# A change to a kernel

A Trainium2 kernel in raw Bass. Each change is traced through the code before it is run; then its result is given, and at the end why.

## The inputs

From the reference program:

~~~python
D_MODEL = 1024
BATCH = 1
SEQ = 256
DEPTH = 2
GRID_W = 64
CTX_LEN = 256
HEAD_DIM = 64
Q_BLOCK = 128
ROPE_THETA = 10000.0
EPS = 1e-6
N_MOD = 6
POOL_GROUPS = 4
POOL_WINDOWS = (2, 4, 8, 16)
POOL_GROUP_DIM = 64
POOL_WIDTH = POOL_GROUPS * POOL_GROUP_DIM
DIFF_HEADS = 6
DIFF_V_DIM = 2 * HEAD_DIM
DIFF_QK_WIDTH = DIFF_HEADS * 2 * HEAD_DIM
DIFF_WIDTH = DIFF_HEADS * DIFF_V_DIM
EVEN_IN_SIZES = (POOL_WIDTH, DIFF_QK_WIDTH, DIFF_QK_WIDTH, DIFF_WIDTH)
EVEN_OUT = POOL_WIDTH + DIFF_WIDTH
GQA_HEADS = 8
GQA_KV_HEADS = 2
GQA_REP = GQA_HEADS // GQA_KV_HEADS
NA_HEADS = 8
NA_WIN_ROWS = 8
NA_WIN_COLS = 16
ODD_IN_SIZES = (GQA_HEADS * HEAD_DIM, GQA_KV_HEADS * HEAD_DIM, GQA_KV_HEADS * HEAD_DIM,
                NA_HEADS * HEAD_DIM, NA_HEADS * HEAD_DIM, NA_HEADS * HEAD_DIM)
ODD_OUT = (GQA_HEADS + NA_HEADS) * HEAD_DIM
PEER_HEADS = 8
PEER_N_KEYS = 128
PEER_N_EXPERTS = PEER_N_KEYS * PEER_N_KEYS
PEER_KEY_DIM = 128
PEER_TOPK = 16
PEER_BLOCK = 128
~~~

The reference program's inputs, by name, type and shape:

~~~text
x: float32 [1, 256, 1024]
c: float32 [1, 1024]
ctx: float32 [1, 256, 1024]
c_ctx: float32 [1024]
l0_ada_w: float32 [1024, 6144]
l0_ada_b: float32 [6144]
l0_norm1: float32 [1024]
l0_norm2: float32 [1024]
l0_w_in: float32 [1024, 2560]
l0_w_out: float32 [1024, 1024]
l0_pool_w: float32 [4, 64, 64]
l0_pool_scale: float32 [256]
l0_diff_qnorm: float32 [64]
l0_diff_knorm: float32 [64]
l0_lambda_q1: float32 [64]
l0_lambda_k1: float32 [64]
l0_lambda_q2: float32 [64]
l0_lambda_k2: float32 [64]
l0_diff_subln: float32 [128]
l0_peer_wq: float32 [1024, 2048]
l0_peer_keys: float32 [8, 2, 128, 128]
l0_peer_u: float32 [16384, 1024]
l0_peer_v: float32 [16384, 1024]
l1_ada_w: float32 [1024, 6144]
l1_ada_b: float32 [6144]
l1_norm1: float32 [1024]
l1_norm2: float32 [1024]
l1_w_in: float32 [1024, 2304]
l1_w_out: float32 [1024, 1024]
l1_gqa_qnorm: float32 [64]
l1_gqa_knorm: float32 [64]
l1_na_qnorm: float32 [64]
l1_na_knorm: float32 [64]
l1_na_rpb: float32 [8, 15, 31]
l1_peer_wq: float32 [1024, 2048]
l1_peer_keys: float32 [8, 2, 128, 128]
l1_peer_u: float32 [16384, 1024]
l1_peer_v: float32 [16384, 1024]
~~~

## The kernel

This version passes the check below. Parts that the changes do not touch are left out, as marked.

~~~python
from contextlib import ExitStack
import numpy as np
import concourse.bass as bass
from concourse import mybir
F32 = mybir.dt.float32
F32R = mybir.dt.float32r
U32 = mybir.dt.uint32
ALU = mybir.AluOpType
ACT = mybir.ActivationFunctionType
AX_X = mybir.AxisListType.X
ds = bass.ds
P = 128
D = 1024
KT = D // P
NCTX, NLAT = 256, 256
NT = NCTX + NLAT
HD = 64
EPS = 1e-6
LAM_INIT = 0.2
HEADS = 8
KEYS = 128
TOPK = 16
NEG = -3.0e38
CW = 256
CHUNK = KT * CW
RAW = 4
ADA_CH = 6 * D // CW
IN_CH = (10, 9)
OUT_CH = D // CW
# ... lines 30 to 45 stand in the diff
SMALL, _at = {}, 0
for _n, _w in SMALL_SIZES:
    SMALL[_n] = (_at, _at + _w)
# ... lines 49 to 53 left out
A_CS, A_TMP, A_POOLM = 11264, 11776, 15872
A_QJ, A_KEYS, A_REP, A_CAND, A_CREP, A_EQ = 0, 1024, 3072, 3584, 4608, 5632
A_SMALL, A_IDXG, A_IDXT = 7680, 8704, 10240
A_WCH, A_ONEHOT, A_CUR = 0, 11776, 13824
A_WG, A_GE, A_PT, A_ACC = 0, 4096, 5120, 14336
# ... lines 59 to 70 left out
for _l in range(2):
# ... lines 72 to 75 left out
        for _w, _j in _units:
# ... lines 77 to 85 left out
class Steps:
    def __init__(self, sem):
        self.sem, self.n = sem, 0
    def inc(self):
        self.n += 1
        return self.sem, 1
    def restart(self):
        self.n = 0
def backbone(nc, xT, small, stream, poolm, cs, bias, keys, out):
    with ExitStack() as ctx:
        def sb(name, shape, dt=F32):
            return ctx.enter_context(nc.sbuf_tensor(name, shape, dt))
        sems = {}
        def sem(name):
            if name not in sems:
                sems[name] = ctx.enter_context(nc.semaphore(name))
            return sems[name]
        wdram = nc.dram_tensor("gate_matrix", (P, NT // TL, KEYS, TL), F32, kind="Internal").ap()
        x = sb("x", [P, KT, NT])
        h_hi = sb("h_hi", [P, KT, NT], F32R)
        h_lo = sb("h_lo", [P, KT, NT], F32R)
        raw = sb("raw", [P, RAW, CHUNK])
        w_hi = sb("w_hi", [P, 2, CHUNK], F32R)
        w_lo = sb("w_lo", [P, 2, CHUNK], F32R)
        p_hi = sb("p_hi", [P, 4, NT], F32R)
        p_lo = sb("p_lo", [P, 4, NT], F32R)
        sm = sb("sm", [P, SMALL_W])
        mod = sb("mod", [P, 2, 48, 2])
        gainmod = sb("gainmod", [P, 4, KT, 2])
# ... lines 115 to 120 stand in the diff
        bank = [ctx.enter_context(nc.psum_tensor(f"bank{i}", [P, 512], F32)) for i in range(8)]
        def view(at, *shape):
            n = int(np.prod(shape))
# ... lines 124 to 129 left out
        def small_of(name, a=0, b=None):
            lo, hi = SMALL[name]
            return sm[:, lo + a:(hi if b is None else lo + b)]
        ident, blockones, rotT, iota, ones = (small_of(n) for n in ("ident", "blockones", "rotT", "iota", "ones"))
        c_in = small_of("c").rearrange("p (a s) -> p a s", s=2)
        rw = [raw[:, s, :].rearrange("p (k n) -> p k n", k=KT) for s in range(RAW)]
        wsplit = [(w_hi[:, s, :], w_lo[:, s, :]) for s in range(2)]
        wk = [tuple(w.rearrange("p (k n) -> p k n", k=KT) for w in pair) for pair in wsplit]
        tmp = [view(A_TMP + 512 * i, 512) for i in range(8)]
        sq, qg, std = tmp[0:2], tmp[2:4], tmp[4:6]
# ... lines 140 to 146 left out
        STREAMS = ((0, NCTX, NT), (1, 0, NCTX))
        def streams(c0):
            return [s for s in STREAMS if s[1] >= c0]
        def first_col(l, peer):
# ... lines 151 to 158 stand in the diff
        def split_lo(dve, m, i=0, per=0):
            dve.wait_ge(sem("hi_done"), i * per + (m + 1))
            dve.tensor_tensor(w_lo[:, m % 2, :], raw[:, N_OF_M[m] % RAW, :], w_hi[:, m % 2, :],
                              ALU.subtract).then_inc(sem("lo_done"), 1)
        def split_ready(pe, m, i=0, per=0):
            pe.wait_ge(sem("lo_done"), i * per + (m + 1))
        def mm3(pe, dst, pairs):
            last = None
            for k, ((ah, al), (bh, bl)) in enumerate(pairs):
                pe.matmul(dst, ah, bh, start=(k == 0), stop=False)
# ... lines 169 to 177 stand in the diff
            return y_pool[:, kt, :] if kt < 2 else q_of[0][:, kt - 2, :]
        def attention_units(l):
            if l == 0:
                return [(h, c, NT if c >= NCTX else NCTX, h, (P * h,), None)
                        for h in range(6) for c in (NCTX, NCTX + P, 0, P)]
# ... lines 183 to 191 stand in the diff
            def raw_free(n, i=0, per=0):
                what, l, j = KIND[n - RAW]
                if what == "ada":
                    sp.wait_ge(sem("ada_used"), i * per + (ADA_CH * l + j + 1))
                else:
                    sp.wait_ge(sem("lo_done"), i * per + (M0[what, l] + j + 1))
            def load(n, i=0, per=0):
                if n >= RAW:
                    raw_free(n, i, per)
# ... lines 201 to 219 stand in the diff
                for n in range(n0, n0 + RAW):
                    load(n)
                with sp.Fori(0, tokens // (2 * TL)) as i:
                    for c in range(2):
                        sp.wait_ge(sem(f"w_evac{l}"), i * 16 + (4 + 8 * c + 8))
                        sp.dma_start(wdram[:, ds(i * 2 + c, 1)].rearrange("p a b c -> p (a b c)"),
                                     view(A_WCH + 4096 * c, 4096)).then_inc(sem(f"w_out{l}_{c}"), 16)
                load(n0 + RAW)
                for c in range(2):
                    sp.wait_ge(sem(f"w_out{l}_{c}"), 16 + 16 * (tokens // (2 * TL)))
# ... lines 230 to 236 left out
                with sp.Fori(0, GROUPS // 4 - 1) as i:
                    for half in range(2):
                        for k in range(4):
                            load(n0 + RAW + 1 + 4 * half + k, i, 8)
                        sp.wait_ge(sem(f"pm_done{l}"), i * 8 + (2 + 4 * half + 4))
# ... lines 242 to 244 left out
            peer(0)
            for n in range(N0["in", 1], N0["peer", 1]):
                load(n)
            peer(1)
            sp.wait_ge(sem("x_done"), 2)
            sp.dma_start(out, x[:, :, NCTX:NT]).then_inc(sem("out_done"), 16)
# ... lines 251 to 279 stand in the diff
                    kind, rope, _, lat = tiles[j]
                    g, b, c0 = 13 * l + j - l, j % 2, NCTX if lat else 0
                    pe.wait_ge(sem("post_sq"), g + 1)
                    if j >= 2:
                        pe.wait_ge(sem("post_std"), g - 1)
                    pe.matmul(bank[2 + b][:, c0:NT], blockones, sq[b][:, c0:NT], start=True,
# ... lines 286 to 291 left out
                for c in range(IN_CH[l]):
                    m = m0 + c
                    split_ready(pe, m)
                    for what, j in UNITS[l, c]:
                        if what == "t":
                            g = 13 * l + j - l
# ... lines 298 to 304 stand in the diff
                        else:
                            _, col, width, _, _ = vunits[j]
                            if j == 0:
                                heads_stats(nt - 1)
# ... lines 309 to 338 left out
            def attention(l):
# ... lines 340 to 353 left out
                def turn(u):
# ... lines 355 to 358 left out
                    for i in range(1 + l):
                        for kb in range(nk // P):
                            dst = bank[4 + (u % 2 if l == 0 else i)][:, kb * P:kb * P + P]
# ... lines 362 to 384 left out
            def subln():
                for h in range(6):
# ... lines 387 to 389 left out
                    pe.matmul(bank[h % 2][:], ones, sq[h % 2], start=True, stop=True).then_inc(sem("sub_ss"), 1)
# ... lines 391 to 402 left out
            def choose(l):
                c0 = first_col(l, True)
                tokens = NT - c0
                m0, qj = M0["wq", l], view(A_QJ, 2, NT)
                kv = view(A_KEYS, 16, KEYS)
# ... lines 408 to 413 stand in the diff
                            split_ready(pe, m0 + j // 2, i, 4)
                        pe.wait_ge(sem(f"qj_done{l}"), i * 8 + (j + 1))
                        last = feature_tile(pe, bank[j % 2][:, 0:tokens], (m0 + j // 2) % 2, P * (j % 2), c0)
                        last.then_inc(sem("split_used" if j % 2 else f"qj_in{l}"), 1)
                    def score(j):
                        pe.wait_ge(sem(f"qj_done{l}"), i * 8 + (j + 3))
                        pe.wait_ge(sem(f"sc_free{l}"), i * 8 + (j + 1))
                        for tt in range(tokens // P):
                            last = pe.matmul(bank[2 + j % 2][:, tt * P:tt * P + P], qj[:, j % 2, tt * P:tt * P + P],
                                             kv[:, ds(i * 8 + j, 1), :].rearrange("p a b -> p (a b)"),
                                             start=True, stop=True)
                        last.then_inc(sem(f"sc_done{l}"), 1)
                    query(0)
# ... lines 427 to 432 stand in the diff
                idxg = view(A_IDXG, 3, 4, P)
                pe.wait_ge(sem("chosen"), l + 1)
                for a in range(3):
                    for tt in range(ntt):
                        last = pe.transpose(bank[4 + a][:, tt * P:tt * P + P], idxg[:, a, tt, :], ident)
                    last.then_inc(sem("choices_turned"), 1)
            def build(l):
                tokens = NT - first_col(l, True)
                oh = view(A_ONEHOT, 4, 4, P)
                pe.sem_inc(sem(f"w_done{l}"), 2)
# ... lines 443 to 450 left out
            def experts(l):
                c0 = first_col(l, True)
                T = NT - c0
                m0 = M0["peer", l]
# ... lines 455 to 462 left out
                def down(m, g, i, mi):
                    split_ready(pe, m, mi, 8)
                    pe.wait_ge(sem(f"plo_done{l}"), i * 8 + (2 * g + 2 + 2))
                    hi, lo = wsplit[m % 2]
# ... lines 467 to 479 left out
                for g in range(4):
                    if g < 3:
                        up(m0 + 1 + 2 * g, g + 1, r, r)
                        down(m0 + 2 + 2 * g, g, r, r)
                    else:
                        down(m0 + PEER_CH - 1, 3, r, 0)
# ... lines 486 to 494 stand in the diff
                attention(l)
                if l == 0:
                    subln()
# ... lines 498 to 514 stand in the diff
                    if q % 2:
                        act.wait_ge(sem("out_evac"), KT * l + kt + 1)
                    elif q == 2:
# ... lines 518 to 535 stand in the diff
                def deviation(j):
                    kind, _, _, lat = tiles[j]
                    g, b, c0 = 13 * l + j - l, j % 2, NCTX if lat else 0
# ... lines 539 to 541 left out
                    act.activation(std[b][:, c0:NT], bank[2 + b][:, c0:NT], ACT.Sqrt, bias=eps64 if kind == "q" else eps1,
                                   scale=1.0 if kind == "q" else 1.0 / HD).then_inc(sem("post_std"), 1)
                for c in range(IN_CH[l]):
                    split_hi(act, M0["in", l] + c + 1)
                    for what, j in UNITS[l, c]:
                        if what == "t":
# ... lines 548 to 553 left out
                            act.activation(sq[b][:, c0:NT], bank[b][:, c0:NT], ACT.Square).then_inc(sem("post_sq"), 1)
# ... lines 555 to 557 left out
                            act.activation(qg[b][:, c0:NT], bank[b][:, c0:NT], ACT.Identity,
                                           scale=small_of("gain", gain, gain + 1)).then_inc(sem("post_qg"), 1)
                            if j >= 1:
                                deviation(j - 1)
                        else:
# ... lines 563 to 565 left out
                            for tt in range(4):
                                done, count = DONE[l, "v", j, tt]
                                act.wait_ge(sem(done), count)
                                dst = u_tok if is_pool else v_of[l]
                                act.activation(dst[:, tt, at:at + width], bank[6 + tt % 2][:, 0:width],
                                               ACT.Copy).then_inc(sem("v_evac"), 1)
            def pool():
# ... lines 573 to 575 left out
                for pr in range(2):
                    act.wait_ge(sem("pool_y"), pr + 1)
                    act.activation(y_pool[:, pr, :], bank[4 + pr][:], ACT.Identity,
                                   scale=small_of("pscale", pr, pr + 1)).then_inc(sem("pool_evac"), 1)
            def attention(l):
                units, base = attention_units(l), 24 * l
                act.wait_ge(sem("post_done"), 12 + 13 * l)
                def exps(u):
                    nk, st = units[u][2], stats[:, u % 2, :]
                    if u >= 2:
                        act.wait_ge(sem("turned"), base + u - 1)
                    for i in range(2):
                        act.wait_ge(sem("max_done"), 2 * (base + u) + i + 1)
                        act.activation(tmp[2 * (u % 2) + i][:, 0:nk], bank[2 * (u % 2) + i][:, 0:nk], ACT.Exp,
                                       bias=st[:, i:i + 1], accum_out=st[:, 2 + i:3 + i]).then_inc(sem("exp_done"), 1)
# ... lines 591 to 604 left out
            def subln():
# ... lines 606 to 612 left out
                for h in range(6):
                    if h >= 2:
                        act.wait_ge(sem("sub_ss"), h - 1)
                    act.activation(sq[h % 2], q_of[0][:, h, :], ACT.Square).then_inc(sem("sub_sq"), 1)
# ... lines 617 to 619 left out
            def mixed(l):
                c0 = first_col(l, True)
                for kt in range(KT):
# ... lines 623 to 629 left out
                    act.activation(h_hi[:, kt, c0:NT], mixer_out(l, kt), ACT.Copy).then_inc(sem("yhi"), 1)
            def project_out(l):
                for c in range(OUT_CH - 1):
                    split_hi(act, M0["out", l] + c + 1)
            def choose(l):
# ... lines 635 to 645 stand in the diff
                                act.wait_ge(sem("split_used"), i * 4 + (m0 + h + 1))
                            else:
                                act.wait_ge(sem(f"qj_in{l}"), i * 4 + (h + 1))
# ... lines 649 to 654 stand in the diff
                           .then_inc(sem(f"gexp_done{l}"), 1)
            def turn_choices(l):
                tokens = NT - first_col(l, True)
# ... lines 658 to 662 left out
            def build(l):
                tokens = NT - first_col(l, True)
                act.sem_inc(sem(f"w_evac{l}"), 4)
                for c in range(2):
                    act.sem_inc(sem(f"w_out{l}_{c}"), 16)
# ... lines 668 to 677 left out
            def experts(l):
                T = NT - first_col(l, True)
                m0 = M0["peer", l]
                ge, pt = view(A_GE, 2, NT), view(A_PT, 2, NT)
                act.sem_inc(sem(f"ge_done{l}"), 4)
                def gelu(e, i):
                    if e % 2:
                        act.wait_ge(sem("split_used"), i * 8 + (m0 + max(e - 2, 0) + 1))
# ... lines 686 to 690 left out
                    act.wait_ge(sem("split_used"), i * 8 + (m0 - 1 + 2 * (e // 2)))
                    act.activation(p_hi[:, e % 4, 0:T], pt[:, e % 2, 0:T], ACT.Copy).then_inc(sem(f"phi_done{l}"), 1)
# ... lines 693 to 708 left out
                if l == 0:
                    split_hi(act, M0["in", 1])
            act.wait_ge(sem("small_in"), 16)
# ... lines 712 to 720 stand in the diff
                    pool()
                attention(l)
                if l == 0:
# ... lines 724 to 729 stand in the diff
                build(l)
                experts(l)
        @block.vector
        def _(dve):
# ... lines 734 to 767 stand in the diff
            def project(l):
                tiles, vunits = TILES[l], VUNITS[l]
                nt = len(tiles)
                dve.wait_ge(sem(f"cs_in{l}"), 16)
                def finish(j):
                    kind, rope, _, lat = tiles[j]
                    g, b, c0 = 13 * l + j - l, j % 2, NCTX if lat else 0
                    slot = sum(t[0] == kind for t in tiles[:j])
                    dst = (q_of if kind == "q" else k_of)[l][:, slot, :]
                    dlat = dst[:, 0:NLAT] if lat and l == 1 else dst[:, NCTX:NT]
                    dve.wait_ge(sem("post_std"), g + 1)
                    dve.reciprocal(std[b][:, c0:NT], std[b][:, c0:NT]).then_inc(*st.inc())
                    dve.wait_ge(sem("post_rot"), g + 1)
                    if rope:
                        dve.tensor_tensor(t1[b], qg[b][:, NCTX:NT], cos_sin[:, 0, :], ALU.mult).then_inc(*st.inc())
                        dve.tensor_tensor(t2[b], bank[4 + b][:, 0:NLAT], cos_sin[:, 1, :], ALU.mult).then_inc(*st.inc())
                        settle()
                        dve.tensor_tensor(t1[b], t1[b], t2[b], ALU.add).then_inc(*st.inc())
# ... lines 786 to 788 left out
                        dve.tensor_tensor(dlat, t1[b], std[b][:, NCTX:NT], ALU.mult).then_inc(sem("post_done"), 1)
                    else:
                        settle()
                        width = NT - c0
                        dve.tensor_tensor(dst[:, 0:width], qg[b][:, c0:NT], std[b][:, c0:NT],
                                          ALU.mult).then_inc(sem("post_done"), 1)
# ... lines 795 to 878 left out
            def choose(l):
                tokens = NT - first_col(l, True)
                ntt = tokens // P
                m0 = M0["wq", l]
# ... lines 883 to 893 left out
                def top16(src, again, vals, idxs, after_reads=None):
                    for tt in range(ntt):
                        dve.max(vals(tt)[:, 0:8], src(tt)).then_inc(*ts.inc())
                    dve.wait_ge(ts.sem, ts.n)
                    for tt in range(ntt):
                        dve.max_index(idxs(tt)[:, 0:8], vals(tt)[:, 0:8], src(tt)).then_inc(*ts.inc())
                        dve.match_replace(again(tt), vals(tt)[:, 0:8], src(tt), NEG).then_inc(*ts.inc())
                    dve.wait_ge(ts.sem, ts.n)
                    for tt in range(ntt):
                        last = dve.max(vals(tt)[:, 8:16], again(tt)).then_inc(*ts.inc())
                    if after_reads is not None:
                        dve.tensor_copy(gate[:], ones[:, 0:1]).then_inc(after_reads, 1)
                    dve.wait_ge(ts.sem, ts.n)
# ... lines 907 to 912 stand in the diff
                    split_lo(dve, m0, i, 4)
                    for h in range(4):
                        if h < 3:
                            split_lo(dve, m0 + h + 1, i, 4)
# ... lines 917 to 923 left out
                        dve.tensor_tensor(cand[:, 0:ntt, :].rearrange("p t (a b) -> p t a b", a=TOPK),
# ... lines 925 to 927 left out
                                          .broadcast_to([P, ntt, TOPK, TOPK]), ALU.add).then_inc(*ts.inc())
# ... lines 929 to 932 left out
                        dve.tensor_tensor(gd, tv[:, 0:ntt, :], tv[:, 0:ntt, 0:1].broadcast_to([P, ntt, TOPK]),
                                          ALU.subtract).then_inc(sem(f"gd_done{l}"), 1)
                        tpf = tp[:, 0:ntt, :].rearrange("p t k -> p (t k)")
                        dve.tensor_scalar(pab[0][:, 0:ntt * TOPK], tpf, 4, None, ALU.logical_shift_right).then_inc(*ts.inc())
                        dve.tensor_scalar(pab[1][:, 0:ntt * TOPK], tpf, 15, None, ALU.bitwise_and).then_inc(*ts.inc())
                        dve.wait_ge(ts.sem, ts.n)
                        for a in range(2):
                            dve.tensor_tensor(eq[a], pab[a][:, 0:ntt * TOPK].rearrange("p (k a) -> p k a", a=1)
                                              .broadcast_to([P, ntt * TOPK, TOPK]),
                                              iota[:, 0:TOPK].rearrange("p (k a) -> p k a", k=1)
                                              .broadcast_to([P, ntt * TOPK, TOPK]), ALU.is_equal).then_inc(*ts.inc())
                        dve.wait_ge(ts.sem, ts.n)
                        for a in range(2):
                            e4 = eq[a].rearrange("p (t k) a -> p t k a", t=ntt)
                            dve.tensor_tensor(e4, e4, si[:, 0:ntt, a, :].rearrange("p t (k a) -> p t k a", k=1)
                                              .broadcast_to([P, ntt, TOPK, TOPK]), ALU.mult).then_inc(*ts.inc())
                        dve.wait_ge(ts.sem, ts.n)
                        col = ds(i * 64 + TOPK * h, TOPK)
                        for a in range(2):
                            dve.tensor_reduce(idxg[:, a, 0:ntt, col], eq[a].rearrange("p (t k) a -> p t k a", t=ntt),
                                              AX_X, ALU.add).then_inc(*ts.inc())
                        dve.wait_ge(sem(f"gexp_done{l}"), i * 4 + (h + 1))
                        dve.tensor_reduce(gsum[:, 0:ntt], gd, AX_X, ALU.add).then_inc(*ts.inc())
                        dve.wait_ge(ts.sem, ts.n)
                        dve.reciprocal(gsum[:, 0:ntt], gsum[:, 0:ntt]).then_inc(*ts.inc())
                        dve.wait_ge(ts.sem, ts.n)
                        dve.tensor_tensor(idxg[:, 2, 0:ntt, col], gd,
# ... lines 960 to 965 stand in the diff
                idxt, cur = view(A_IDXT, 3, NT), view(A_CUR, 3, 2 * TL)
                oh = view(A_ONEHOT, 4, 4, P)
                dve.wait_ge(sem("choices_evac"), 3 * (l + 1))
                bs = sem(f"cur_done{l}")
                dve.sem_inc(sem(f"onehots{l}"), 1)
                with dve.Fori(0, tokens // (2 * TL)) as i:
                    dve.wait_ge(sem(f"onehots{l}"), i * 16 + 1)
                    dve.tensor_copy(cur, idxt[:, :, ds(i * (2 * TL), 2 * TL)]).then_inc(bs, 1)
# ... lines 974 to 982 left out
            def experts(l):
                c0 = first_col(l, True)
                T = NT - c0
                m0, acc = M0["peer", l], view(A_ACC, KT, NT)
                done = sem(f"acc_done{l}")
                dve.memset(acc, 0.0).then_inc(done, 4)
                def add(g, i, dts, m):
# ... lines 990 to 1019 left out
            lam = small_of("lam")
            dve.tensor_tensor(lamv[0:HD, 0:2], lam[0:HD, 0:2], lam[0:HD, 2:4], ALU.mult).then_inc(sem("lam_prod"), 1)
            dve.tensor_scalar(sub8[:], small_of("subln"), 1.0 - LAM_INIT, None, ALU.mult).then_inc(*st.inc())
            dve.wait_ge(sem("lam_exp"), 1)
# ... lines 1024 to 1033 stand in the diff
                if l == 0:
# ... lines 1035 to 1044 stand in the diff
        def _(pool):
            def load_keys(l):
                pool.wait_ge(sem("ylo"), KT * (l + 1))
                pool.dma_start(view(A_KEYS, 2048), keys[l]).then_inc(sem(f"keys_in{l}"), 16)
            def experts(l):
                T = NT - first_col(l, True)
                ntc = T // TL
                ge, pt = view(A_GE, 2, NT), view(A_PT, 2, NT)
                pool.sem_inc(sem(f"pm_done{l}"), 2)
                pool.sem_inc(sem(f"plo_done{l}"), 2)
                def gated(e, i, wr):
# ... lines 1056 to 1061 left out
                    pool.tensor_tensor(pt[:, e % 2, 0:T].rearrange("p (a b) -> p a b", b=TL),
                                       ge[:, e % 2, 0:T].rearrange("p (a b) -> p a b", b=TL), wg,
                                       ALU.mult).then_inc(sem(f"pm_done{l}"), 1)
                    pool.wait_ge(sem(f"phi_done{l}"), i * 8 + (e + 1))
                    pool.tensor_tensor(p_lo[:, e % 4, 0:T], pt[:, e % 2, 0:T], p_hi[:, e % 4, 0:T],
                                       ALU.subtract).then_inc(sem(f"plo_done{l}"), 1)
# ... lines 1068 to 1078 left out
def constants():
    f = np.float32
    ident = np.eye(P, dtype=f)
# ... lines 1082 to 1095 left out
    for g, win in enumerate((2, 4, 8, 16)):
        for i in range(256):
            lo, hi = max(i - win // 2, 0), min(i + win // 2, 256)
# ... lines 1099 to 1106 left out
    return dict(ident=ident, blockones=blockones, rotT=rot.T, iota=iota, ones=np.ones((P, P), f), namask=namask,
                eps=eps), cs, poolm
def chunks_of(w):
    n = w.shape[1] // CW
    return w.reshape(KT, P, n, CW).transpose(2, 1, 0, 3).reshape(n, P, CHUNK)
# ... lines 1112 to 1114 left out
def lay_out(a):
    f = np.float32
    cols = lambda v: np.asarray(v).reshape(-1, P).T
    parts = []
    for what, l, _ in PARTS:
# ... lines 1120 to 1122 left out
        elif what == "in":
# ... lines 1124 to 1126 left out
            else:
                cq, ck, cv, nq, nk, nv = np.split(w, [512, 640, 768, 1280, 1792], 1)
                w = np.concatenate([pair_heads(cq, 1), nq, ck, nk, cv, nv], 1)
            parts.append(chunks_of(w))
        elif what == "out":
            w = g("w_out")
            if l == 1:
# ... lines 1134 to 1140 stand in the diff
            order = np.empty((PEER_CH, P, CHUNK), f)
            order[0] = u[0]
            order[1:PEER_CH - 1:2] = u[1:]
            order[2:PEER_CH - 1:2] = v[:-1]
            order[PEER_CH - 1] = v[-1]
# ... lines 1146 to 1148 left out
    xT = np.ascontiguousarray(x.T.reshape(KT, P, NT).transpose(1, 0, 2))
# ... lines 1150 to 1156 left out
    fields = dict(
        consts,
        c=c2.reshape(KT, P, 2).transpose(1, 0, 2).reshape(P, KT * 2),
        ada_b=np.concatenate([cols(a["l0_ada_b"]), cols(a["l1_ada_b"])], 1),
        norm=np.concatenate([cols(a[n]) for n in ("l0_norm1", "l0_norm2", "l1_norm1", "l1_norm2")], 1),
# ... lines 1162 to 1173 left out
    bias = rpb.reshape(8, 2, P, 256).transpose(2, 0, 1, 3).reshape(P, 4096)
    return dict(xT=xT, small=small, stream=stream, poolm=poolm, cs=cs, bias=np.ascontiguousarray(bias),
                keys=np.ascontiguousarray(keys))
# ... lines 1177 to 1187 left out
~~~

## The check

Each version is built for the chip and then run in the instruction-level simulator with its race detector on. The run must end, and the outputs must be finite and agree with the reference within bounds. A version can fail by a data race, a semaphore race, a deadlock, NaN or inf, wrong values, a read of memory that it has not written, or a refusal by the build. The simulator fills memory that was never written with NaN and refuses most reads of bytes that still belong to an earlier tile.

## Change 1, to the kernel above

~~~diff
--- before.py
+++ after.py
@@ -30,16 +30,22 @@
 WQ_CH = HEADS
 PEER_CH = 128
 GROUPS = PEER_CH // 2
-PARTS = [("ada", 0, ADA_CH), ("in", 0, IN_CH[0]), ("out", 0, OUT_CH), ("wq", 0, WQ_CH), ("ada", 1, ADA_CH),
-         ("peer", 0, PEER_CH), ("in", 1, IN_CH[1]), ("out", 1, OUT_CH), ("wq", 1, WQ_CH), ("peer", 1, PEER_CH)]
+PARTS = [("ada", 0, ADA_CH), ("in", 0, IN_CH[0]), ("out", 0, OUT_CH), ("wq", 0, WQ_CH), ("peer", 0, PEER_CH),
+         ("in", 1, IN_CH[1]), ("out", 1, OUT_CH), ("wq", 1, WQ_CH), ("peer", 1, PEER_CH)]
+ADA_BODY = ADA_CH // 2
+ADA_HEAD = ADA_CH // HEADS
 N0, M0, KIND = {}, {}, []
 _m = 0
 for _what, _l, _k in PARTS:
     N0[_what, _l], M0[_what, _l] = len(KIND), _m
-    KIND += [(_what, _l, _j) for _j in range(_k)]
+    for _j in range(_k):
+        KIND.append((_what, _l, _j))
+        if (_what, _l) == ("wq", 0):
+            KIND += [("ada", 1, ADA_HEAD * _j + _i) for _i in range(ADA_HEAD)]
     _m += 0 if _what == "ada" else _k
 N_CHUNKS = len(KIND)
 N_OF_M = [n for n, k in enumerate(KIND) if k[0] != "ada"]
+N_OF_ADA = [[n for n, k in enumerate(KIND) if k[:2] == ("ada", l)] for l in range(2)]
 SMALL_SIZES = [("c", KT * 2), ("ada_b", 2 * 48), ("norm", 4 * KT), ("gain", 6), ("subln", 1), ("pscale", 2),
                ("poolw", 2 * HD), ("lam", 4), ("ident", P), ("blockones", P), ("rotT", P), ("iota", P),
                ("ones", P), ("namask", 64), ("eps", 2)]
@@ -115,6 +121,7 @@
         silu_c = sb("silu_c", [P, KT, 2])
         lamv = sb("lamv", [P, 8])
         sub8 = sb("sub8", [P, 1])
+        ada_row = sb("ada_row", [2, 2, CW])
         stats = sb("stats", [P, 2, 8])
         gate = sb("gate", [P, 1])
         arena = sb("arena", [P, ARENA])
@@ -151,8 +158,8 @@
             return NCTX if l == 1 else 0
         def chunk_ready(eng, n, i=0):
             eng.wait_ge(sem(f"raw_ready{n % RAW}"), i * 16 + 16 * (n // RAW + 1))
-        def split_hi(act, m, i=0, per=0):
-            chunk_ready(act, N_OF_M[m], i * (per // RAW))
+        def split_hi(act, m, i=0, per=0, rounds=None):
+            chunk_ready(act, N_OF_M[m], i * (per // RAW if rounds is None else rounds))
             if m >= 2:
                 act.wait_ge(sem("split_used"), i * per + (m - 1))
             act.activation(w_hi[:, m % 2, :], raw[:, N_OF_M[m] % RAW, :], ACT.Copy).then_inc(sem("hi_done"), 1)
@@ -169,9 +176,19 @@
                 pe.matmul(dst, al, bh, start=False, stop=False)
                 last = pe.matmul(dst, ah, bl, start=False, stop=(k == len(pairs) - 1))
             return last
-        def feature_tile(pe, dst, slot, col, c0):
+        def feature_tile(pe, dst, slot, col, c0, norm=None):
+            if norm is not None:
+                for k in range(KT):
+                    pe.wait_ge(sem("nlo"), KT * norm + k + 1)
+                    ah, al = (w[:, k, col:col + P] for w in wk[slot])
+                    pe.matmul(dst, ah, h_hi[:, k, c0:NT], start=(k == 0), stop=False)
+                    pe.matmul(dst, al, h_hi[:, k, c0:NT], start=False, stop=False)
+                    last = pe.matmul(dst, ah, h_lo[:, k, c0:NT], start=False, stop=(k == KT - 1))
+                return last
             return mm3(pe, dst, [((wk[slot][0][:, k, col:col + P], wk[slot][1][:, k, col:col + P]),
                                   (h_hi[:, k, c0:NT], h_lo[:, k, c0:NT])) for k in range(KT)])
+        def norm_t(kt):
+            return tmp[3 + kt % 3]
         def mixer_out(l, kt):
             if l == 1:
                 return q_of[1][:, kt, :]
@@ -183,9 +200,6 @@
             units = [(j, c, NT, 0, (0, HD), None) for j in range(4) for c in (0, P)]
             return units + [(4 + j, P * b, NT, 1 + j, (P + P * j, P + P * j + HD), (4 * j + b, 4 * j + 2 + b))
                             for j in range(4) for b in range(2)]
-        def nh_count(q, kt):
-            per = [2, 2, 2, 1]
-            return KT * sum(per[:q]) + per[q] * (kt + 1)
         block = ctx.enter_context(nc.Block())
         @block.sync
         def _(sp):
@@ -201,19 +215,16 @@
                 src = stream[n] if isinstance(i, int) else stream[ds(i * per + n, 1)].rearrange("a p n -> (a p) n")
                 sp.dma_start(raw[:, n % RAW, :], src).then_inc(sem(f"raw_ready{n % RAW}"), 16)
             sp.dma_start(sm[:], small).then_inc(sem("small_in"), 16)
+            sp.dma_start(x[:], xT).then_inc(sem("x_in"), 16)
             for n in range(RAW):
                 load(n)
-            sp.dma_start(x[:], xT).then_inc(sem("x_in"), 16)
             sp.dma_start(view(A_CS, 2 * NLAT), cs).then_inc(sem("cs_in0"), 16)
             sp.dma_start(view(A_POOLM, 2048), poolm).then_inc(sem("poolm_in"), 16)
             with sp.Fori(0, ADA_CH // RAW - 1) as i:
                 for k in range(RAW):
                     load(RAW + k, i, RAW)
-            for n in range(ADA_CH, N0["ada", 1] + RAW):
+            for n in range(ADA_CH, N0["peer", 0]):
                 load(n)
-            with sp.Fori(0, ADA_CH // RAW - 1) as i:
-                for k in range(RAW):
-                    load(N0["ada", 1] + RAW + k, i, RAW)
             def peer(l):
                 n0 = N0["peer", l]
                 tokens = NT - first_col(l, True)
@@ -251,29 +262,39 @@
             sp.wait_ge(sem("out_done"), 16)
         @block.tensor
         def _(pe):
+            def ada_chunk(l, c, i, rounds):
+                n = N_OF_ADA[l][c]
+                row = bank[6 if c % 2 else 4][0:2, 0:CW]
+                chunk_ready(pe, n, i * rounds)
+                pe.wait_ge(sem(f"row_evac{l}"), i * ADA_BODY + (c + 1))
+                for kt in range(KT):
+                    last = pe.matmul(row, silu_c[:, kt, :], rw[n % RAW][:, kt, :], start=(kt == 0), stop=(kt == KT - 1))
+                last.then_inc(sem("ada_used"), 1)
+            def ada_turn(l, c, i):
+                if c == 0:
+                    pe.wait_ge(sem(f"mod_evac{l}"), i + 1)
+                pe.wait_ge(sem(f"row_evac{l}"), i * ADA_BODY + (c + 3))
+                for half in range(2):
+                    last = pe.matmul(bank[7][:, 4 * c + 2 * half:4 * c + 2 * half + 2],
+                                     ada_row[0:2, c % 2, half * P:half * P + P], ident[0:2, 0:2], start=True, stop=True)
+                last.then_inc(sem(f"mod_turned{l}"), 1)
             def ada(l):
-                n0 = N0["ada", l]
-                dst = bank[7]
                 pe.wait_ge(sem("silu_done"), 1)
-                with pe.Fori(0, ADA_CH // RAW) as i:
-                    for k in range(RAW):
-                        chunk_ready(pe, n0 + k, i)
-                        for half in range(2):
-                            for kt in range(KT):
-                                last = pe.matmul(dst[:, ds(i * 16 + 4 * k + 2 * half, 2)],
-                                                 rw[(n0 + k) % RAW][:, kt, half * P:half * P + P], silu_c[:, kt, :],
-                                                 start=(kt == 0), stop=(kt == KT - 1))
-                        last.then_inc(sem("ada_used"), 1)
+                pe.sem_inc(sem(f"mod_turned{l}"), 2)
+                with pe.Fori(0, 2) as i:
+                    ada_chunk(l, 0, i, ADA_BODY // RAW)
+                    for c in range(1, ADA_BODY):
+                        ada_chunk(l, c, i, ADA_BODY // RAW)
+                        ada_turn(l, c - 1, i)
+                    ada_turn(l, ADA_BODY - 1, i)
             def norm(q):
                 c0 = 0 if q < 3 else NCTX
-                pe.wait_ge(sem("mod_done"), q // 2 + 1)
                 for kt in range(KT):
                     pe.wait_ge(sem("nsq"), KT * q + kt + 1)
-                    pe.matmul(bank[7][:, c0:NT], ones, sq[kt % 2][:, c0:NT], start=(kt == 0),
+                    pe.matmul(bank[5][:, c0:NT], ones, sq[kt % 2][:, c0:NT], start=(kt == 0),
                               stop=(kt == KT - 1)).then_inc(sem("nsq_used"), 1)
             def project(l):
                 m0 = M0["in", l]
-                pe.wait_ge(sem("nlo"), KT * (2 * l + 1))
                 tiles, vunits = TILES[l], VUNITS[l]
                 nt = len(tiles)
                 def heads_stats(j):
@@ -298,7 +319,8 @@
                             if j >= 2:
                                 pe.wait_ge(sem("post_qg"), g - 1)
                             c0 = NCTX if tiles[j][3] else 0
-                            last = feature_tile(pe, bank[j % 2][:, c0:NT], m % 2, P * (j % 2), c0)
+                            last = feature_tile(pe, bank[j % 2][:, c0:NT], m % 2, P * (j % 2), c0,
+                                                2 * l if j == 0 else None)
                             last.then_inc(sem(DONE[l, "t", j, 0][0]), 1)
                             if j >= 1:
                                 heads_stats(j - 1)
@@ -408,6 +430,8 @@
                 pe.wait_ge(sem("nlo"), KT * (2 * l + 2))
                 pe.wait_ge(sem(f"keys_in{l}"), 16)
                 pe.sem_inc(sem(f"sc_done{l}"), 2)
+                if l == 0:
+                    pe.sem_inc(sem("mod_turned1"), 2)
                 with pe.Fori(0, 2) as i:
                     def query(j):
                         if j % 2 == 0:
@@ -427,6 +451,13 @@
                     for j in range(1, 8):
                         query(j)
                         score(j - 1)
+                        if l == 0 and j % 2:
+                            for c in range(ADA_HEAD * (j // 2), ADA_HEAD * (j // 2) + ADA_HEAD):
+                                ada_chunk(1, c, i, ADA_HEAD * 4 * 4 // 3 // RAW)
+                                if c:
+                                    ada_turn(1, c - 1, i)
+                    if l == 0:
+                        ada_turn(1, ADA_BODY - 1, i)
                     score(7)
             def turn_choices(l):
                 ntt = (NT - first_col(l, True)) // P
@@ -486,9 +517,11 @@
             pe.wait_ge(sem("small_in"), 16)
             pe.wait_ge(sem("lam_prod"), 1)
             pe.matmul(bank[6][:, 0:2], ones[0:HD, :], lamv[0:HD, 0:2], start=True, stop=True).then_inc(sem("lam_dot"), 1)
+            norm(0)
             ada(0)
             for l in range(2):
-                norm(2 * l)
+                if l:
+                    norm(2 * l)
                 project(l)
                 if l == 0:
                     pool()
@@ -498,17 +531,19 @@
                 project_out(l)
                 norm(2 * l + 1)
                 choose(l)
-                if l == 0:
-                    ada(1)
                 turn_choices(l)
                 build(l)
                 experts(l)
         @block.scalar
         def _(act):
             eps1, eps64 = small_of("eps", 0, 1), small_of("eps", 1, 2)
-            def norm(q):
-                c0, l, part = (0 if q < 3 else NCTX), q // 2, 3 * (q % 2)
-                hh, rstd = tmp[5:7], tmp[2]
+            def row(l, c, i):
+                act.wait_ge(sem("ada_used"), i * ADA_BODY + (ADA_CH * l + c + 1))
+                act.wait_ge(sem(f"mod_turned{l}"), i * ADA_BODY + (c + 1))
+                act.activation(ada_row[0:2, c % 2, :], bank[6 if c % 2 else 4][0:2, 0:CW], ACT.Copy)\
+                   .then_inc(sem(f"row_evac{l}"), 1)
+            def deviation_all(q):
+                c0, l, rstd = (0 if q < 3 else NCTX), q // 2, tmp[2]
                 for kt in range(KT):
                     if kt >= 2:
                         act.wait_ge(sem("nsq_used"), KT * q + kt - 1)
@@ -518,18 +553,16 @@
                         act.wait_ge(sem("x_done"), 1)
                     act.activation(sq[kt % 2][:, c0:NT], x[:, kt, c0:NT], ACT.Square).then_inc(sem("nsq"), 1)
                 act.wait_ge(sem("nsq_used"), KT * (q + 1))
-                act.activation(rstd[:, c0:NT], bank[7][:, c0:NT], ACT.Sqrt, bias=eps1,
+                act.activation(rstd[:, c0:NT], bank[5][:, c0:NT], ACT.Sqrt, bias=eps1,
                                scale=1.0 / D).then_inc(sem("nstd"), 1)
+            def norm(q):
+                c0, l, part = (0 if q < 3 else NCTX), q // 2, 3 * (q % 2)
                 for kt in range(KT):
                     act.wait_ge(sem("nt"), KT * q + kt + 1)
-                    if kt >= 2:
-                        act.wait_ge(sem("nlo"), KT * q + kt - 1)
                     for s, lo, hi in streams(c0):
-                        act.activation(hh[kt % 2][:, lo:hi], tmp[3 + kt % 2][:, lo:hi], ACT.Identity,
-                                       bias=mod[:, l, part * KT + kt, s:s + 1],
-                                       scale=gainmod[:, q, kt, s:s + 1]).then_inc(sem("nh"), 1)
-                    act.wait_ge(sem("nh"), nh_count(q, kt))
-                    act.activation(h_hi[:, kt, c0:NT], hh[kt % 2][:, c0:NT], ACT.Copy).then_inc(sem("nhi"), 1)
+                        last = act.activation(h_hi[:, kt, lo:hi], norm_t(kt)[:, lo:hi], ACT.Identity,
+                                              bias=mod[:, l, part * KT + kt, s:s + 1])
+                    last.then_inc(sem("nhi"), 1)
             def project(l):
                 tiles, vunits = TILES[l], VUNITS[l]
                 nt = len(tiles)
@@ -635,11 +668,14 @@
                 tokens = NT - first_col(l, True)
                 m0, qj = M0["wq", l], view(A_QJ, 2, NT)
                 act.sem_inc(sem(f"qj_done{l}"), 2)
+                if l == 0:
+                    act.sem_inc(sem("row_evac1"), 2)
                 with act.Fori(0, 2) as i:
-                    split_hi(act, m0, i, 4)
+                    rounds = 4 if l == 0 else 1
+                    split_hi(act, m0, i, 4, rounds)
                     for h in range(4):
                         if h < 3:
-                            split_hi(act, m0 + h + 1, i, 4)
+                            split_hi(act, m0 + h + 1, i, 4, rounds)
                         for p in range(2):
                             j = 2 * h + p
                             if p:
@@ -649,6 +685,9 @@
                             act.wait_ge(sem(f"sc_done{l}"), i * 8 + (j + 1))
                             act.activation(qj[:, p, 0:tokens], bank[p][:, 0:tokens], ACT.Copy)\
                                .then_inc(sem(f"qj_done{l}"), 1)
+                        if l == 0:
+                            for c in range(ADA_HEAD * h, ADA_HEAD * h + ADA_HEAD):
+                                row(1, c, i)
                         act.wait_ge(sem(f"gd_done{l}"), i * 4 + (h + 1))
                         gd = view(A_SMALL + 576, 64)
                         act.activation(gd[:, 0:tokens // P * TOPK], gd[:, 0:tokens // P * TOPK], ACT.Exp)\
@@ -712,9 +751,16 @@
             act.activation(silu_c[:], c_in, ACT.Silu).then_inc(sem("silu_done"), 1)
             act.wait_ge(sem("lam_dot"), 1)
             act.activation(lamv[:, 2:4], bank[6][:, 0:2], ACT.Exp).then_inc(sem("lam_exp"), 1)
+            act.wait_ge(sem("x_in"), 16)
+            deviation_all(0)
+            act.sem_inc(sem("row_evac0"), 2)
+            with act.Fori(0, 2) as i:
+                for c in range(ADA_BODY):
+                    row(0, c, i)
             split_hi(act, 0)
-            act.wait_ge(sem("x_in"), 16)
             for l in range(2):
+                if l:
+                    deviation_all(2)
                 norm(2 * l)
                 project(l)
                 if l == 0:
@@ -724,6 +770,7 @@
                     subln()
                 mixed(l)
                 project_out(l)
+                deviation_all(2 * l + 1)
                 norm(2 * l + 1)
                 choose(l)
                 turn_choices(l)
@@ -734,34 +781,43 @@
             st = Steps(sem("dve_step"))
             def settle():
                 dve.wait_ge(st.sem, st.n)
-            def modulation(l):
-                dve.wait_ge(sem("ada_used"), ADA_CH * (l + 1))
-                adab = small_of("ada_b", 48 * l, 48 * l + 48).rearrange("p (j s) -> p j s", s=1).broadcast_to([P, 48, 2])
-                dve.tensor_tensor(mod[:, l], bank[7][:, 0:96].rearrange("p (j s) -> p j s", s=2), adab,
-                                  ALU.add).then_inc(*st.inc())
-                settle()
+            def modulation(l, i):
+                n = 2 * ADA_BODY
+                dve.wait_ge(sem(f"mod_turned{l}"), i * ADA_BODY + (ADA_BODY + 2))
+                adab = small_of("ada_b", 48 * l, 48 * l + 48)[:, ds(i * n, n)]
+                dve.tensor_tensor(mod[:, l, ds(i * n, n), :], bank[7][:, 0:2 * n].rearrange("p (j s) -> p j s", s=2),
+                                  adab.rearrange("p (j s) -> p j s", s=1).broadcast_to([P, n, 2]),
+                                  ALU.add).then_inc(sem(f"mod_evac{l}"), 1)
+            def gains(l):
+                dve.wait_ge(sem(f"mod_evac{l}"), 3)
                 for w in range(2):
                     g = small_of("norm", KT * (2 * l + w), KT * (2 * l + w) + KT)
                     g = g.rearrange("p (j s) -> p j s", s=1).broadcast_to([P, KT, 2])
                     part = 3 * w + 1
-                    last = dve.scalar_tensor_tensor(gainmod[:, 2 * l + w], mod[:, l, part * KT:part * KT + KT, :], 1.0, g,
-                                                    ALU.add, ALU.mult)
-                last.then_inc(sem("mod_done"), 1)
-            def norm(q):
-                c0 = 0 if q < 3 else NCTX
-                hh, rstd = tmp[5:7], tmp[2]
+                    dve.scalar_tensor_tensor(gainmod[:, 2 * l + w], mod[:, l, part * KT:part * KT + KT, :], 1.0, g,
+                                             ALU.add, ALU.mult).then_inc(*st.inc())
+                settle()
+            def inverse_deviation(q):
+                c0, rstd = (0 if q < 3 else NCTX), tmp[2]
                 dve.wait_ge(sem("nstd"), q + 1)
                 dve.reciprocal(rstd[:, c0:NT], rstd[:, c0:NT]).then_inc(*st.inc())
                 settle()
+            def norm(q):
+                c0, l, part, rstd = (0 if q < 3 else NCTX), q // 2, 3 * (q % 2), tmp[2]
                 def low(kt):
                     dve.wait_ge(sem("nhi"), KT * q + kt + 1)
-                    dve.tensor_tensor(h_lo[:, kt, c0:NT], hh[kt % 2][:, c0:NT], h_hi[:, kt, c0:NT],
-                                      ALU.subtract).then_inc(sem("nlo"), 1)
+                    for s, lo, hi in streams(c0):
+                        last = dve.scalar_tensor_tensor(h_lo[:, kt, lo:hi], norm_t(kt)[:, lo:hi],
+                                                        mod[:, l, part * KT + kt, s:s + 1], h_hi[:, kt, lo:hi],
+                                                        ALU.add, ALU.subtract)
+                    last.then_inc(sem("nlo"), 1)
                 for kt in range(KT):
-                    if kt >= 2:
-                        dve.wait_ge(sem("nh"), nh_count(q, kt - 2))
-                    dve.tensor_tensor(tmp[3 + kt % 2][:, c0:NT], x[:, kt, c0:NT], rstd[:, c0:NT],
-                                      ALU.mult).then_inc(sem("nt"), 1)
+                    if kt >= 3:
+                        dve.wait_ge(sem("nlo"), KT * q + kt - 2)
+                    for s, lo, hi in streams(c0):
+                        last = dve.scalar_tensor_tensor(norm_t(kt)[:, lo:hi], x[:, kt, lo:hi],
+                                                        gainmod[:, q, kt, s:s + 1], rstd[:, lo:hi], ALU.mult, ALU.mult)
+                    last.then_inc(sem("nt"), 1)
                     if kt:
                         low(kt - 1)
                 low(KT - 1)
@@ -907,6 +963,8 @@
                     for tt in range(ntt):
                         dve.max_index(idxs(tt)[:, 8:16], vals(tt)[:, 8:16], again(tt)).then_inc(*ts.inc())
                 dve.sem_inc(sem(f"sc_free{l}"), 2)
+                if l == 0:
+                    dve.sem_inc(sem("mod_evac1"), 1)
                 with dve.Fori(0, 2) as i:
                     dve.sem_clear(ts.sem)
                     ts.restart()
@@ -960,6 +1018,8 @@
                                           gsum[:, 0:ntt].rearrange("p (t k) -> p t k", k=1)
                                           .broadcast_to([P, ntt, TOPK]), ALU.mult).then_inc(*ts.inc())
                         dve.wait_ge(ts.sem, ts.n)
+                    if l == 0:
+                        modulation(1, i)
                 dve.tensor_copy(gate[:], ones[:, 0:1]).then_inc(sem("chosen"), 1)
             def build(l):
                 tokens = NT - first_col(l, True)
@@ -1024,10 +1084,16 @@
             dve.tensor_tensor(lamv[:, 5:6], lamv[:, 3:4], lamv[:, 2:3], ALU.subtract).then_inc(*st.inc())
             settle()
             dve.tensor_scalar(lamv[:, 4:5], lamv[:, 5:6], -LAM_INIT, None, ALU.add).then_inc(*st.inc())
+            dve.wait_ge(sem("x_in"), 16)
+            inverse_deviation(0)
+            dve.sem_inc(sem("mod_evac0"), 1)
+            with dve.Fori(0, 2) as i:
+                modulation(0, i)
+            gains(0)
             split_lo(dve, 0)
-            modulation(0)
-            dve.wait_ge(sem("x_in"), 16)
             for l in range(2):
+                if l:
+                    inverse_deviation(2)
                 norm(2 * l)
                 project(l)
                 attention(l)
@@ -1035,10 +1101,11 @@
                     subln()
                 mixed(l)
                 project_out(l)
+                inverse_deviation(2 * l + 1)
                 norm(2 * l + 1)
                 choose(l)
                 if l == 0:
-                    modulation(1)
+                    gains(1)
                 build(l)
                 experts(l)
         @block.gpsimd
@@ -1134,7 +1201,11 @@
                 w = np.concatenate([pair_heads(w[:512], 0), w[512:]], 0)
             parts.append(chunks_of(w))
         elif what == "wq":
-            parts.append(chunks_of(g("peer_wq")))
+            w = chunks_of(g("peer_wq"))
+            if l == 0:
+                ada = chunks_of(np.asarray(a["l1_ada_w"])).reshape(HEADS, ADA_HEAD, P, CHUNK)
+                w = np.concatenate([w[:, None], ada], 1).reshape(-1, P, CHUNK)
+            parts.append(w)
         else:
             u = g("peer_u").reshape(P, GROUPS, 2, KT, P).transpose(1, 4, 3, 2, 0).reshape(GROUPS, P, CHUNK)
             v = g("peer_v").reshape(P, GROUPS, 2, D).transpose(1, 0, 2, 3).reshape(GROUPS, P, CHUNK)
~~~

### Trace

1. The diff, hunk by hunk.
 - PARTS/KIND: layer 1's 24 ada chunks are interleaved into ("wq",0), three after each wq chunk. N_OF_ADA, ADA_BODY=12 and ADA_HEAD=3 are new.
 - New SBUF `ada_row` [2,2,256].
 - split_hi gains `rounds`. feature_tile gains `norm`, with waits on nlo per k. norm_t is tmp[3..5]. nh_count is gone.
 - SP: x is loaded earlier, loads 24..69 are unrolled, and the ada-1 loop is gone.
 - PE: ada_chunk writes rows into banks 4/6, ada_turn writes bank 7, norm moves to bank 5, and the ada-1 work sits in choose(0).
 - ACT: row, deviation_all, norm without hh.
 - DVE: modulation by halves, gains, inverse_deviation, fused norm.
 - New semaphores row_evac, mod_turned and mod_evac, each per layer. nh and mod_done are dropped.
 - Host: the stream is interleaved to match.

2. Numbering. N0: in 24, out 34, wq 38, and peer at 38+32=70. M0: in 0, out 10, wq 14, peer 22, since `_m` adds `_k`=8 only. N_OF_M[14+h]=38+4h, always slot 2; ada chunks take slots 3, 0, 1. The host concatenates [8,1]+[8,3] and reshapes to 32 chunks: wq0, ada0..2, wq1 and so on. Both orders agree.

3. SP loads. The Fori runs 5 trips over n=4..23, waiting `ada_used` ≥ 4i+j+1. Load 24 waits for 21. Load 42 waits for lo_done of wq0 (KIND[38]), and load 43 for ada_used ≥ 25. Load 54 waits for wq3. In peer(0), loads 70..73 wait for wq7 and ada_used ≥ 46, 47, 48. All values are reached: the total is 48.

4. Rounds. ada(0) advances 12 chunks a trip, 12//4=3 rounds. choose(0) advances 16 chunks a half; `3*4*4//3//4` = 4, and split_hi has rounds=4 for l=0. For l=1 the wq chunks are contiguous, 4 a trip, rounds=1. Trip i=1: m0+4 is chunk 54, 54//4+1=14 rounds; the wait is 16*(38//4+1)+64 = 224 = 16*14. Exact.

5. Row handshake. Presets: row_evac 2, mod_turned 2, mod_evac 1.
 - Chunk c waits row_evac ≥ c+1, so row c-2 is out of that bank.
 - Row c waits mod_turned ≥ c+1, so turn c-2 has released ada_row[c%2].
 - Turn c waits row_evac ≥ c+3, so row c is written.
 - Trip 1, c=0: row_evac ≥ 13 means rows up to 10 (bank 4's last). mod_turned ≥ 13 means turn 10 (slot 0's last).
 - modulation waits 14, then 26: all 12 turns of each half. Turn 0 of trip 1 waits mod_evac ≥ 2, which is modulation of trip 0, so bank 7 is not overwritten while DVE reads it.

6. Shapes. silu_c[:,kt,:] is [128,2] stationary and rw is [128,256] moving: the output is [2,256] fp32, within a bank. The turn takes K=2, M=128, N=2 into columns 4c+2half. Twelve chunks fill 48 columns, read as 24 by 2, at `ds(i*24,24)` of mod and ada_b. Column 2c+half is feature block j. Each half of a turn is a single start=True matmul, so the Trainium skill's PSUM rule about first_mm clearing a bank's bits breaks no open sum in bank 7. ada_row is written whole for partitions 0:2 before each read.

7. Does the start deadlock? ACT: silu, lam exp, x_in, squares. PE: lam_dot, norm(0), ada(0). DVE: lam, x_in, waits nstd, reciprocal, then presets mod_evac0. PE's turn 0 waits for that preset; nstd comes from ACT after PE's norm(0). ACT then presets row_evac0. No cycle. Bank 6 held lam_dot; chunk 1 writes it after norm(0), whose squares follow ACT's Exp in its FIFO.

8. Does choose(0) deadlock?
 - h=0: PE does query 0, query 1, score 0, then chunks 0..2 with turns 0 and 1. ACT splits chunk 42 (needs lo_done of wq0), copies j=0 and 1 (split_used from query 1, sc_done preset 2), then rows 0..2. None needs score 1.
 - Then gd_done ≥ 1 needs scores 0 and 1. PE reaches score 1 at j=2 without a row beyond 1.
 - j=3: turn 2 needs row 2; turn 3 needs row 3, after ACT's Exp for h=0 and copies 2 and 3. Copy 3 needs sc_done ≥ 4, scores 0 and 1, already issued.
 - Last: turn 11 stands before score(7). Row 11 follows copy 7, which needs sc_done ≥ 8, scores 0..5. ACT's wait on gd_done for h=3 comes after the rows. Closed.
 - i=1: chunk 54's loader waits for wq3's lo_done; chunks 51..53 wait for ada 6..8. All earlier work.

9. Banks in choose(0): queries 0/1, scores 2/3, rows 4/6, turns 7. turn_choices writes 4..6 after `chosen`, issued after modulation(1,1), which needs turn 11 and so row 11. Experts start after DVE's gains(1), which waits mod_evac1 ≥ 3.

10. Bank 5 for norm. For q=2, `x_done` covers all expert sums. For q=1 and 3, PE's first norm matmul waits only for the first square, hence out_evac ≥ KT*l+1. Whether project_out leaves an unread tile in bank 5 lies in left-out lines; no printed line shows one. The next bank 5 writer after Sqrt is behind nlo.

11. Norm pipeline. norm_t(kt) is rewritten at kt ≥ 3 after `nlo` ≥ KT*q+kt-2, so low(kt-3) is done, which waited for nhi, ACT's read. At kt=3: nlo ≥ 1. At kt=7: nlo ≥ 5. Only the second stream's instruction increments nt, nhi and nlo. Does the first stream's write escape? The Trainium skill gives ACT and DVE strict FIFO queues, yet warns that a DVE read directly behind a DVE write can be stale. Here every consumer waits for the later instruction's completion, so the earlier one, ahead on the same in-order pipe, has landed.

12. Values: norm_t = x*gain*rstd, h_hi = round(norm_t+mod), h_lo = (norm_t+mod)-h_hi. Same as before up to rounding. Identity without scale is 1.0. mod reaches ACT through nt, after gains settled. For q=3 only stream 0 runs, columns 256:512.

13. Early start of project. Tile 0's k loop waits nlo 16l+k+1; its last k waits for all eight. ACT writes sq[0] and qg[0]=tmp[2] (rstd) only after tile 0 is done, so every norm read of tmp has ended. At l=1 the same count begins at KT*2=16. The norm-before h_hi readers are closed by nsq_used, since PE's norm matmuls stand behind them.

14. Space, bytes per partition. x, h_hi, h_lo 49152; raw 32768; w pair 32768; p pair 16384; sm 991*4=3964; mod 768; gainmod 256; silu_c, lamv, sub8, stats, gate 168; ada_row 2048. Sum 138276. ARENA is left out; printed views reach 14336+4096=18432 words, 73728 bytes. Total 212004 against about 212,800, so about 800 remain; 32-byte rounding costs under 100. It fits if ARENA ends there.

15. Weighing. No fault is met. The riskiest new access is PE's rewrite of rows and bank 7 inside choose(0), closed by `row_evac` c+1 and `mod_evac` i+1. The tight SBUF total and project_out's unseen banks remain as doubts. The forecast is a pass.

Verdict before the run: it passes the check (chance of passing: 80 in 100).

### Result

The version passed the check.

## Why change 1 passed

A near version failed with a data race:

~~~text
PsumBankConflict: PSUM bank conflict (core 0): Activation READ(bank6) and the earlier PE WRITE(bank6) both use PSUM bank 6, partitions 0-31, and nothing orders them: the earlier instruction is PE instruction #25 and engine Activation is only synchronized with PE instructions through #17.
Prior Instruction I-631 :  PE Matmult out=[dt.float32@bank6_set+256:[[512, 2], [1, 256]]] in=[dt.float32@raw_set+3840:[[8192, 128], [1, 256]], dt.float32@silu_c_set+14:[[16, 128], [1, 2]]] start_tensor_calc=False stop_tensor_calc=True tile_size=(128, 32) tile_position=(0, 0)  update:S[ada_used]++1
[cut]
~~~

From that version to this one:

~~~diff
--- before.py
+++ after.py
@@ -265,5 +265,5 @@
             def ada_chunk(l, c, i, rounds):
                 n = N_OF_ADA[l][c]
-                row = bank[6][0:2, 256 * (c % 2):256 * (c % 2) + 256]
+                row = bank[6 if c % 2 else 4][0:2, 0:CW]
                 chunk_ready(pe, n, i * rounds)
                 pe.wait_ge(sem(f"row_evac{l}"), i * ADA_BODY + (c + 1))
@@ -541,5 +541,5 @@
                 act.wait_ge(sem("ada_used"), i * ADA_BODY + (ADA_CH * l + c + 1))
                 act.wait_ge(sem(f"mod_turned{l}"), i * ADA_BODY + (c + 1))
-                act.activation(ada_row[0:2, c % 2, :], bank[6][0:2, 256 * (c % 2):256 * (c % 2) + 256], ACT.Copy)\
+                act.activation(ada_row[0:2, c % 2, :], bank[6 if c % 2 else 4][0:2, 0:CW], ACT.Copy)\
                    .then_inc(sem(f"row_evac{l}"), 1)
             def deviation_all(q):
~~~

The tightest place is the overlap of one `row` read with the next `ada_chunk` write. With `row_evac` preset to 2, PE's chunk c waits `row_evac{l}` ≥ c+1, which proves only that row c-2 has been read. So PE may write chunk c+1 while ACT still reads row c; that overlap is intended.

What makes it legal is `bank[6 if c % 2 else 4][0:2, 0:CW]`: neighbouring chunks lie in different banks, and the same bank returns two chunks later, when the wait covers it.

The near version put both in bank 6, in column halves. Its message names ACT's read of bank 6 against PE #25, ordered only through #17. Counting PE matmuls: `lam_dot` is 1, `norm(0)` 2 to 9, chunk 0 10 to 17, chunk 1 18 to 25. `bank6_set+256` and `silu_c_set+14` fit the last matmul of chunk 1. So row 0's read, ordered after chunk 0, met chunk 1's write.

The deciding rule stands in the message (same bank, partitions 0-31, unordered) and in the Trainium skill's PSUM page: two engines on one bank and quadrant collide even at disjoint columns.

Bank 7 is guarded otherwise: turn 0 waits `mod_evac{l}` ≥ i+1. A run of this version on a chip: not run.

The trace in hindsight. The forecast was right. Step 5 carried it, with "row c-2 is out of that bank", and step 9 listed "rows 4/6". Neither asked whether row c's read and chunk c+1's write share a bank, which is the overlap that the near version fails on; the alternation was taken in without being named as the guard. No step is found false. Step 10 rested on left-out lines of `project_out`, and step 14 on an unprinted `ARENA`; the pass settles that the build fits and that the simulator met no bank 5 conflict. In step 11, "the earlier one, ahead on the same in-order pipe, has landed" is inferred from FIFO order; the pass does not settle it for the chip.

To carry over. When a two-deep handshake lets PE write one PSUM buffer while ACT reads the other, check that the two buffers lie in different banks (or quadrants); disjoint columns of one bank still collide.
